# A change to a kernel

A Trainium2 kernel in raw Bass. Each change is traced through the code before it is run; then its result is given, and at the end why.

## The inputs

From the reference program:

~~~python
D_MODEL = 1024
BATCH = 1
SEQ = 256
DEPTH = 2
GRID_W = 64
CTX_LEN = 256
EPS = 1e-6
N_MOD = 6
HEAD_DIM = 64
N_Q_HEADS = 8
N_KV_HEADS = 2
Q_PER_KV = N_Q_HEADS // N_KV_HEADS
WINDOW = 128
ATTN_BLOCK = 128
BAND = 3 * ATTN_BLOCK
ROPE_BASE = 10000.0
FNET_GROUPS = 4
FNET_GROUP_DIM = 128
FNET_WIDTH = FNET_GROUPS * FNET_GROUP_DIM
HYENA_WIDTH = 512
HYENA_ORDER = 2
SHORT_CONV = 3
FILTER_EMB = 33
FILTER_BANDS = (FILTER_EMB - 1) // 2
FILTER_HIDDEN = 64
DECAY_TARGET = 1e-2
FAST_DECAY_PCT = 0.3
SLOW_DECAY_PCT = 1.5
ATTN_WIDTH = N_Q_HEADS * HEAD_DIM
KV_WIDTH = N_KV_HEADS * HEAD_DIM
N_BRANCHES = 3
Q_OFF = 0
K_OFF = Q_OFF + ATTN_WIDTH
V_OFF = K_OFF + KV_WIDTH
F_OFF = V_OFF + KV_WIDTH
H_OFF = F_OFF + FNET_WIDTH
G_OFF = H_OFF + (HYENA_ORDER + 1) * HYENA_WIDTH
IN_WIDTH = G_OFF + N_BRANCHES * D_MODEL
N_EXPERTS = 16
N_GROUPS = 4
EXPERTS_PER_GROUP = N_EXPERTS // N_GROUPS
TOP_K = 2
EXPERT_FF = 1024
EXPERT_BLOCK = 128
~~~

The reference program's inputs, by name, type and shape:

~~~text
x: float32 [1, 256, 1024]
c: float32 [1, 1024]
ctx: float32 [1, 256, 1024]
c_ctx: float32 [1024]
w_mod: float32 [2, 1024, 6144]
b_mod: float32 [2, 6144]
norm_mix: float32 [2, 1024]
norm_ffn: float32 [2, 1024]
w_in: float32 [2, 1024, 5888]
attn_sink: float32 [2, 8]
conv_w: float32 [2, 3, 1536]
conv_b: float32 [2, 1536]
filt_w1: float32 [2, 33, 64]
filt_b1: float32 [2, 64]
filt_freq: float32 [2, 64]
filt_w2: float32 [2, 64, 64]
filt_b2: float32 [2, 64]
filt_w3: float32 [2, 64, 2048]
hyena_bias: float32 [2, 2, 512]
w_branch_attn: float32 [2, 512, 1024]
w_branch_fnet: float32 [2, 512, 1024]
w_branch_hyena: float32 [2, 512, 1024]
w_out: float32 [2, 1024, 1024]
w_router: float32 [1024, 16]
b_router: float32 [16]
w_exp_gate: float32 [2, 16, 1024, 1024]
w_exp_up: float32 [2, 16, 1024, 1024]
w_exp_down: float32 [2, 16, 1024, 1024]
norm_final: float32 [1024]
~~~

## The kernel

This version passes the check below. Parts that the changes do not touch are left out, as marked.

~~~python
from contextlib import ExitStack
import concourse.bass as bass
from concourse import mybir
F32 = mybir.dt.float32
F32R = mybir.dt.float32r
I32 = mybir.dt.int32
ALU = mybir.AluOpType
ACT = mybir.ActivationFunctionType
AX = mybir.AxisListType
P = 128
D = 1024
KB = D // P
SEQ = 256
DEPTH = 2
HD = 64
NH = 8
# ... lines 17 to 20 left out
CH = 512
SLOT = KB * CH
# ... lines 23 to 25 left out
MOD_BANK = 7
# ... lines 27 to 36 left out
C_ID, C_TRI, C_ONE = 0, 128, 256
# ... lines 38 to 121 left out
        for half in range(2):
# ... lines 123 to 141 left out
GROUPS = [(l, part) for l in range(DEPTH) for part in range(3)]
SCALE_ROWS = [(2, 3), (), (0, 1)]
BIAS_LOADS = [4 + len(SCALE_ROWS[part]) for _, part in GROUPS]
UNITS_BEFORE = [0, KB, 5 * KB, 6 * KB]
RIDES = [{(br, "g", k): 1 for br in range(3) for k in range(8)}
         | {(br, "b", k): 1 for br in range(3) for k in (1, 3, 5)[:3 if br < 2 else 2]},
         {(k // 8, "g", k % 8): 1 for k in range(2, 24, 3)}]
OPENING = [("filter", 0, 0), ("unit", 0), ("unit", 1), ("filter", 0, 1), ("unit", 2), ("unit", 3), ("filter", 0, 2),
# ... lines 150 to 156 stand in the diff
    for l in range(DEPTH):
        for g in range(FILTER_STEPS if l else 0):
            jobs += [(n, "dve") for n in filter_jobs(l, g)]
        jobs += plan_jobs(l)
    order = [n for n, _ in jobs]
    taker = dict(jobs)
# ... lines 163 to 167 left out
    def w_in(l, name, n, cols):
        o = W_OFF[name] + n * CH
        return A["w_in"][l, :, o:o + cols].rearrange("(k p) n -> p k n", p=P)
    mix = []
    layer_start = []
    for l in range(DEPTH):
        layer_start.append(len(mix))
        last = tokens_of(l)[-1]
        for c in ("v", "x1", "x2", "q", "kv", "f"):
            mix.append((("in", l, c), w_in(l, c, 0, 256 if c == "kv" else CH), ("in", l, c, 3 if c == "kv" else last)))
        for br, (g, wb) in enumerate((("ga", "w_branch_attn"), ("gf", "w_branch_fnet"), ("gh", "w_branch_hyena"))):
            mix.append((("g", l, br, 0), w_in(l, g, 0, CH), ("g", l, br, 0, last)))
            mix.append((("g", l, br, 1), w_in(l, g, 1, CH), ("g", l, br, 1, last)))
            mix.append((("b", l, br), A[wb][l].rearrange("(k p) n -> p k n", p=P), ("b", l, br, 1, last)))
        for n in range(2):
            mix.append((("o", l, n), A["w_out"][l, :, n * CH:(n + 1) * CH].rearrange("(k p) n -> p k n", p=P),
                        ("o", l, n, last)))
    slot_at, loads, base_loads, n_mix = {}, [0] * N_RAW, [], 0
    for l in range(DEPTH):
        until = layer_start[l + 1] if l + 1 < DEPTH else len(mix)
# ... lines 188 to 198 left out
    with ctx:
        def sb(name, shape, dt=F32):
            return ctx.enter_context(nc.sbuf_tensor(name, shape, dt))
        def sem(name):
            return ctx.enter_context(nc.semaphore(name))
        bank = [ctx.enter_context(nc.psum_tensor(f"bank{i}", [P, 512], F32)) for i in range(8)]
# ... lines 205 to 211 left out
        work = sb("work", [P, 8192])
        mixed_at = -(-nc.sbuf_base // 32) * 32
        mixed = sb("mixed", [P, 7168])
# ... lines 215 to 223 left out
        M = 3 * SLOT
# ... lines 225 to 266 left out
        conv_w = [mixed[:, at:at + 2048].rearrange("p (j n) -> p j n", j=4) for at in (5120, 3072)]
        qrow = work[:, 6144:8192].rearrange("p (t n) -> p t n", t=4)
        got_a = lent(0, 4096).rearrange("p (i n) -> p i n", i=4)
        got_b = lent(4096, 4096).rearrange("p (i n) -> p i n", i=4)
        qT = mixed[:, 0:2048].rearrange("p (j n) -> p j n", j=4)
        yhT = mixed[:, 0:2048].rearrange("p (j n) -> p j n", j=4)
        kT = mixed[:, 2048:2560]
        vrow = mixed[:, 2560:3072].rearrange("p (t n) -> p t n", t=4)
        yaT = mixed[:, 3072:5120].rearrange("p (j n) -> p j n", j=4)
        frow = mixed[:, 3072:5120].rearrange("p (t n) -> p t n", t=4)
        yfT = mixed[:, 5120:7168].rearrange("p (j n) -> p j n", j=4)
        branch_T = [yaT, yfT, yhT]
        xs = mixed[:, 0:2048].rearrange("p (i n) -> p i n", i=2)
        place = mixed[:, 0:512].rearrange("p (t n) -> p t n", t=4)
        slot_no = mixed[:, 512:640]
        silu = mixed[:, 4096:5120].rearrange("p (i n) -> p i n", i=2)
        hexp = mixed[:, 5120:6144].rearrange("p (i n) -> p i n", i=2)
        ys = work[:, 2048:4096].rearrange("p (i n) -> p i n", i=2)
        over_xT = work[:, 0:1024].rearrange("p (k n) -> p k n", k=KB)
        over_hT = hT_flat[:, 0:1024].rearrange("p (k n) -> p k n", k=KB)
        def parts(name, shape, at):
            return nc.alloc_sbuf_tensor_at(name, shape, F32R, offset=at)
# ... lines 289 to 294 left out
        unit_first = [ring[:, 3 * HALF:4 * HALF], work[:, 0:UNIT], work[:, UNIT:2 * UNIT], work[:, 2 * UNIT:3 * UNIT],
                      hT_flat[:, 0:UNIT], hT_flat[:, UNIT:2 * UNIT], ring[:, 4 * HALF:5 * HALF],
                      ring[:, 5 * HALF:6 * HALF]]
        unit_ride = [work[:, 6144:6144 + UNIT], work[:, 0:UNIT], work[:, UNIT:2 * UNIT]]
        final_w = mixed[:, 2048:3072]
        final_rows = mixed[:, 0:2048].rearrange("p (i n) -> p i n", i=2)
        m_hi = parts("m_hi", [P, 4, 2 * CH], ring_at + 4 * 2 * SLOT)
        m_lo = parts("m_lo", [P, 2 * SLOT], ring_at)
        hT_hi = parts("hT_hi", [P, KB, 512], hT_at)
        hT_lo = parts("hT_lo", [P, 4, KB, P], x_at)
        branch_hi = parts("branch_hi", [P, 4, 512], ring_at + 4 * (M + 4096))
        branch_lo = [parts(f"branch_lo{br}", [P, 4, 512], mixed_at + 4 * at) for br, at in enumerate((3072, 5120, 0))]
        mT_lo = parts("mT_lo", [P, 4, KB, P], ring_at + 4 * M)
        o_hi = parts("o_hi", [P, 4, 2 * CH], ring_at + 4 * (M + 8192))
        c_raw = sb("c_raw", [P, 2, KB])
        c_act = sb("c_act", [P, KB, 2])
        wr = sb("wr", [P, KB, NE])
        br_bc = sb("br_bc", [P, NE])
# ... lines 313 to 318 stand in the diff
        minus_sink = att[:, 0, 0, :]
        top, minus_top, row_sum, inv_row = (att[:, 1, i, :].rearrange("p (i g) -> p i g", g=2) for i in range(4))
        rt = mixed[:, 6144:7168].rearrange("p (i n) -> p i n", i=16)
        rt4 = sb("rt4", [P, 8, 16])
        rt1 = sb("rt1", [P, 8, 4])
        w_tok = sb("w_tok", [P, 2, 4])
        idx_tok = sb("idx_tok", [P, 2, 4], I32)
        tok_id = sb("tok_id", [P, 4], I32)
        idx_exp = sb("idx_exp", [P, NE], I32)
        idx_over = sb("idx_over", [P, 1], I32)
        most = sb("most", [P, 1], I32)
        pace = fcol[:, 0, 0:2]
        idx_beyond = c_raw[:, 0, :].rearrange("p (i t) -> p i t", i=2).bitcast(I32)
        spec_dram = nc.dram_tensor("spec_dram", (DEPTH, P, 2 * 5 * HY), F32, kind="Internal").ap()
        x_dram = nc.dram_tensor("x_dram", (P * 2, D), F32, kind="Internal").ap()
        mod_dram = nc.dram_tensor("mod_dram", (DEPTH, 2, 6, D), F32, kind="Internal").ap()
        hp_dram = nc.dram_tensor("hp_dram", (DEPTH * 2, SEQ + 2, 3 * HY), F32, kind="Internal").ap()
        ys_dram = nc.dram_tensor("ys_dram", (P * NE, D), F32, kind="Internal").ap()
        ys_over = [nc.dram_tensor(f"ys_over{l}", (P * NE * OVER_BLOCKS[l], D), F32, kind="Internal").ap()
                   for l in range(DEPTH)]
        h2_of = [nc.dram_tensor(f"h2_dram{l}", (P * len(tokens_of(l)), D), F32, kind="Internal").ap() for l in range(DEPTH)]
        row_tok_of = [nc.dram_tensor(f"row_tok{l}", (P * ROWS_PER_PART, 1), I32, kind="Internal").ap()
                      for l in range(DEPTH)]
# ... lines 342 to 345 left out
        c_ready = sem("c_ready")
# ... lines 347 to 350 left out
        mod_made = sem("mod_made")
        mm_done = sem("mm_done")
        act_took = sem("act_took")
        dve_took = sem("dve_took")
# ... lines 355 to 366 left out
        filt_loaded = [sem(f"filt_loaded{i}") for i in range(DEPTH)]
        taps_loaded = [sem(f"taps_loaded{i}") for i in range(DEPTH)]
# ... lines 369 to 385 left out
        fcol_loaded = sem("fcol_loaded")
# ... lines 387 to 433 left out
        def group_stage(g):
            at = 2048 if g else 4608
# ... lines 436 to 443 left out
        def unit_src(u):
            l, part = GROUPS[u // KB]
# ... lines 446 to 453 left out
        def quarter_w(l, name, e, q):
            rows = slice(2 * P * q, 2 * P * (q + 1))
# ... lines 456 to 458 left out
        def quarter(key, q):
            cols = 256 if key[0] == "in" and key[2] == "kv" else CH
            at = slot_at[key][0] * SLOT + q * 2 * cols
# ... lines 462 to 488 left out
        def _(sp):
# ... lines 490 to 493 left out
            def conv_weights(l, c):
# ... lines 495 to 497 left out
                sp.dma_start(w[:, 0:3, :], A["conv_w"][l, :, c * HY:(c + 1) * HY].partition_broadcast(P)).then_inc(loaded, 16)
                sp.dma_start(w[:, 3, :], A["conv_b"][l, c * HY:(c + 1) * HY].partition_broadcast(P)).then_inc(loaded, 16)
# ... lines 500 to 513 left out
            for dst, src in filter_weights(0):
                sp.dma_start(dst, src).then_inc(filt_loaded[0], 16)
            for u in range(KB):
# ... lines 517 to 521 left out
                if u == 3:
                    sp.dma_start(const[:, :], A["k_const"]).then_inc(const_loaded, 16)
            owner[3] = (unit_used, 1)
            n = 0
            for l in range(DEPTH):
                until = layer_start[l + 1] if l + 1 < DEPTH else len(mix)
                while n < until:
                    key, src, last = mix[n]
# ... lines 530 to 535 left out
                    for half in range(2):
                        wait_place(2 * s + half)
                        part = slice(half * k2, (half + 1) * k2)
                        sp.dma_start(dst[:, part, :], src[:, part, :]).then_inc(slot_loaded[2 * s + half], 16)
# ... lines 540 to 607 left out
        def _(pool):
            def rows_of(l, j):
                return mod_dram[l, :, j, :].partition_broadcast(P)
            small = [
                (wr[:, :, :], A["w_router"].rearrange("(k p) e -> p k e", p=P)),
                (br_bc[:, :], A["b_router"].partition_broadcast(P)),
                (sink[:, :, :], A["attn_sink"].partition_broadcast(P)),
                (tok_id[:, :], A["k_tok"]),
            ]
            def bias_rows(g):
                l, part = GROUPS[g]
# ... lines 619 to 633 stand in the diff
                                   group_stage(g)[0][32 * j:32 * j + 2, :]).then_inc(mod_stored, 16)
            def load_unit(l, u):
                dst, loaded, _ = unit_at(u)
                if u >= UNITS_BEFORE[l + 1] + 3:
                    pool.wait_ge(unit_used, u - 2)
                pool.dma_start(dst, unit_src(u)).then_inc(loaded, 16)
            pool.dma_start(x[:, 0:2, :], A["x"][0].rearrange("(t p) n -> p t n", p=P)).then_inc(x_loaded, 16)
            pool.dma_start(x[:, 2:4, :], A["ctx"][0].rearrange("(t p) n -> p t n", p=P)).then_inc(x_loaded, 16)
            bias_rows(0)
            for dst, src in small:
                pool.dma_start(dst, src).then_inc(small_loaded, 16)
# ... lines 645 to 649 left out
            for l in range(DEPTH):
# ... lines 651 to 662 left out
            for l in range(DEPTH):
# ... lines 664 to 666 left out
                pool.dma_start(four, A["k_four"]).then_inc(four_loaded, 16)
# ... lines 668 to 670 left out
                u0, u1 = UNITS_BEFORE[l + 1], UNITS_BEFORE[l + 2]
# ... lines 672 to 674 left out
                pool.dma_start(hy_bias, A["hyena_bias"][l].partition_broadcast(P)).then_inc(bias_loaded, 16)
                pool.wait_ge(mm_done, DONE[("pv", l, T[-1], NH // NKV - 1)])
# ... lines 677 to 693 left out
                if len(T) > 2:
                    pool.dma_start(x[:, 2:4, :], A["ctx"][0].rearrange("(t p) n -> p t n", p=P)).then_inc(x_loaded, 16)
# ... lines 696 to 721 left out
                for e in range(1, NE + 2):
# ... lines 723 to 728 left out
                    if e == 2 and l + 1 < DEPTH:
                        pool.wait_ge(dve_took, TAKEN[("tot", l)])
                        for dst, src in filter_weights(l + 1):
                            pool.dma_start(dst, src).then_inc(filt_loaded[l + 1], 16)
                        for dst, src in tap_weights(l + 1):
                            pool.dma_start(dst, src).then_inc(taps_loaded[l + 1], 16)
# ... lines 735 to 776 left out
                if l + 1 < DEPTH:
# ... lines 778 to 785 left out
            pool.dma_start(final_w, A["norm_final"].partition_broadcast(P)).then_inc(final_loaded, 16)
            pool.wait_ge(final_loaded, 16)
        @block.scalar
        def _(act):
            took = [0]
            def take(name):
                assert taker[name] == "act" and TAKEN[name] == took[0] + 1, name
                took[0] += 1
                act.wait_ge(mm_done, DONE[name])
# ... lines 795 to 803 stand in the diff
                for k, tb in enumerate(tbs):
                    ready(k)
                    dump = [hrow[:, i, :] for i in range(2)]
                    if k >= len(dump):
                        act.wait_ge(squared, SQUARES[ph] + k + 1 - len(dump))
                    nc.scalar.activation(dump[k % len(dump)], x[:, tb, :], ACT.Square,
                                         accum_out=stat[:, 0, k:k + 1]).then_inc(squared, 1)
            def square_of(ph, k, tb, out):
                nc.scalar.activation(out, x[:, tb, :], ACT.Square, accum_out=stat[:, 0, k:k + 1]).then_inc(squared, 1)
            def root(ph, at, nt, n=0):
                act.wait_ge(var_ready, ROOTS[ph] + n + 1)
                nc.scalar.activation(stat[:, 2, at:at + nt], stat[:, 1, at:at + nt], ACT.Sqrt).then_inc(root_ready, 1)
# ... lines 816 to 833 left out
            def high_parts(l, tb, half, name, out_sem):
                act.wait_ge(mm_done, DONE[name])
                b = bank[(DONE[name] - 1) % N_BANK]
                nc.scalar.activation(hT_hi[:, 4 * half:4 * half + 4, tb * P:(tb + 1) * P],
                                     b[:, :].rearrange("p (k n) -> p k n", k=4), ACT.Copy).then_inc(out_sem, 1)
            def transposed(l, tb):
                for half in range(2):
                    b = take(("hT", l, 1, tb, half))
# ... lines 842 to 847 left out
            def filter_step(l, g):
                if g < 2:
                    rows = slice(0, 64 if g == 0 else P)
                    act.wait_ge(sin_in, 2 * l + g + 1)
                    nc.scalar.activation(hid[l][rows, 2 + g, :], hid[l][rows, 0, :], ACT.Sin).then_inc(sin_out, 1)
# ... lines 853 to 868 left out
            for l in range(DEPTH):
# ... lines 870 to 885 left out
                for c, name in enumerate(("v", "x1", "x2")):
                    ahead = split_high(("in", l, ("x1", "x2", "q")[c]))
                    begin, end = (len(T) - 1, len(T)) if c == 0 else (0, len(T) // 2)
                    for k, tb in enumerate(T):
# ... lines 890 to 898 left out
                        act.wait_ge(act_took, took[0])
# ... lines 900 to 959 left out
                for br in range(3):
                    for n in range(2):
# ... lines 962 to 970 left out
                        if n == 0:
# ... lines 972 to 974 left out
                            else:
                                act.wait_ge(act_took, TAKEN[("yhT", l, T[-1])])
                                act.wait_ge(dve_took, TAKEN[("pv", l, T[-1], NH // NKV - 1)])
# ... lines 978 to 1023 left out
                def gate(e):
# ... lines 1025 to 1030 left out
                    for n in range(2):
                        nc.scalar.activation(silu[:, n, :], bank[2 + 2 * n][:, :], ACT.Silu).then_inc(silu_done, 1)
# ... lines 1033 to 1068 left out
                with act.If(busiest > P):
                    with act.Fori(0, OVER_BLOCKS[l] * NE) as k:
# ... lines 1071 to 1076 left out
                        for n in range(2):
                            t = nc.scalar.activation(silu[:, n, :], bank[2 + 2 * n][:, :], ACT.Silu)
                        t.then_inc(o["s"], 1)
                        act.wait_ge(o["ht"], k + 1)
                        for half in range(2):
                            t = nc.scalar.activation(over_hT[:, 4 * half:4 * half + 4, :],
                                                     bank[6 + half][:, :].rearrange("p (k n) -> p k n", k=4), ACT.Copy)
                        t.then_inc(o["he"], 1)
                    act.wait_ge(o["d"], OVER_BLOCKS[l] * NE)
                if l + 1 < DEPTH:
# ... lines 1087 to 1093 left out
                for k, tb in enumerate(T):
                    act.wait_ge(got_loaded[k], 32 * (l + 1))
                    nc.scalar.activation(got_a[:, k, :], got_a[:, k, :], ACT.Copy, scale=w_tok[:, 0, k:k + 1])\
# ... lines 1097 to 1100 left out
        def _(dve):
            steps = [0]
            took = [0]
            def link(ins):
                steps[0] += 1
                ins.then_inc(dve_step, 1)
                dve.wait_ge(dve_step, steps[0])
            def take(name):
                assert taker[name] == "dve" and TAKEN[name] == took[0] + 1, name
                took[0] += 1
                dve.wait_ge(mm_done, DONE[name])
                return bank[(DONE[name] - 1) % N_BANK]
            def TT(o, a, b, op):
                return nc.vector.tensor_tensor(o, a, b, op)
            def modulation(g):
                part = GROUPS[g][1]
# ... lines 1117 to 1136 stand in the diff
                link(nc.vector.tensor_scalar(h1, h0, INV_2PI, MAGIC, ALU.mult, ALU.add))
                link(nc.vector.tensor_scalar(h1, h1, -MAGIC, None, ALU.add))
                for part in TWO_PI:
                    link(nc.vector.scalar_tensor_tensor(out=h0, in0=h1, scalar=-part, in1=h0, op0=ALU.mult,
                                                        op1=ALU.add))
                nc.vector.tensor_scalar(h0, h0, PI, -PI, ALU.min, ALU.max).then_inc(sin_in, 1)
# ... lines 1143 to 1146 left out
            def taps(l, o):
                pm = filt_pm[l][o]
                dve.wait_ge(taps_loaded[l], 48)
                for sign in (1, 0):
                    for tt in range(2):
                        b = take(("f3", l, o, sign, tt))
# ... lines 1153 to 1158 left out
            def tap_norm(l, o):
                b = take(("fn", l, o))
                nc.vector.reciprocal(rnorm[l], b[:, :]).then_inc(dve_took, 1)
                dve.wait_ge(dve_took, took[0])
            def tap_spectra(l, o):
                for k in range(5):
                    b = take(("fk", l, o, k))
                    TT(made_spectra[l][:, o, k, :], b[:, :], rnorm[l], ALU.mult).then_inc(dve_took, 1)
                    dve.wait_ge(dve_took, took[0])
# ... lines 1168 to 1177 left out
            def inverse_rms(ph, at, nt, n=0):
                cols = slice(at, at + nt)
                s0, s1, s2, s3, s4 = (stat[:, i, cols] for i in range(5))
                dve.wait_ge(squared, SQUARES[ph] + at + nt)
                nc.vector.tensor_scalar(s1, s0, 1.0 / D, EPS, ALU.mult, ALU.add).then_inc(var_ready, 1)
# ... lines 1183 to 1186 left out
                link(nc.vector.tensor_scalar(s4, s4, -0.5, 1.5, ALU.mult, ALU.add))
                link(TT(s3, s3, s4, ALU.mult))
            def split_low(key):
                for q in range(4):
                    dve.wait_ge(split_hi, 4 * SPLIT_NO[key] + q + 1)
                    cols, n = quarter(key, q)
                    TT(m_lo[:, cols], ring[:, cols], high_of(key, q)[:, 0:n].bitcast(F32), ALU.subtract).then_inc(split_lo, 1)
# ... lines 1194 to 1199 stand in the diff
                        inverse_rms(0, 0, 4)
                    filter_step(*what)
                elif kind == "group":
                    modulation(*what)
            dve.wait_ge(small_loaded, N_SMALL)
            def low_parts(l, tb, half, name, lo, in_sem, v):
                b = take(name)
# ... lines 1207 to 1214 left out
            def modulated(row, k, tb):
                link(nc.vector.scalar_tensor_tensor(out=row, in0=x[:, tb, :], scalar=stat[:, 3, k:k + 1],
                                                    in1=A_bc[:, tb // 2, :], op0=ALU.mult, op1=ALU.mult))
                TT(row, row, B_bc[:, tb // 2, :], ALU.add).then_inc(rows_ready, 1)
# ... lines 1219 to 1239 left out
            def combine(l, k, tb):
# ... lines 1241 to 1246 left out
                TT(x[:, tb, :], x[:, tb, :], gb, ALU.add).then_inc(combined, 1)
                dve.wait_ge(combined, T_BEFORE[l] + k + 1)
            def rotate(src, tb, nh, j, dst):
# ... lines 1250 to 1255 left out
                TT(t0, src.rearrange("p (h d) -> p h d", h=nh), cos, ALU.mult).then_inc(dve_step, 1)
                for b in range(2):
                    TT(t1[:, :, :, b, :], s5[:, :, :, 1 - b, :],
                       sin[:, :, b, :].unsqueeze(1).broadcast_to([P, nh, 2, 16]), ALU.mult).then_inc(dve_step, 1)
# ... lines 1260 to 1267 left out
            for l in range(DEPTH):
                T = tokens_of(l)
                nt = len(T)
                def convolve(c):
                    i = 3 * T_BEFORE[l] + c * nt
                    dve.wait_ge(convw_loaded[c % 2], 32 * ((2 * l + c // 2 if c % 2 == 0 else l) + 1))
                    for tb in T:
# ... lines 1275 to 1280 left out
                        TT(zt, zt, conv_w[c % 2][:, 3, :], ALU.add).then_inc(conv_done, 1)
# ... lines 1282 to 1306 left out
                def query(k, tb):
# ... lines 1308 to 1310 left out
                    if tb < 2:
                        rotate(b[:, :], tb, NH, 0, qrow[:, tb, :]).then_inc(dve_took, 1)
                        dve.wait_ge(dve_took, took[0])
                    else:
# ... lines 1315 to 1317 left out
                        dve.wait_ge(dve_took, took[0])
# ... lines 1319 to 1333 left out
                for tb in range(4):
# ... lines 1335 to 1337 left out
                    if tb < 2:
                        rotate(b[:, 0:P], tb, NKV, 1, kdst).then_inc(dve_took, 1)
                        dve.wait_ge(dve_took, took[0])
                    else:
                        nc.vector.tensor_copy(kdst, b[:, 0:P]).then_inc(dve_took, 1)
                        dve.wait_ge(dve_took, took[0])
# ... lines 1344 to 1352 left out
                def row_sums(i):
# ... lines 1354 to 1357 left out
                    TT(inv_sum[:, i % 2, :, :], ident.unsqueeze(1).broadcast_to([P, NKV, P]),
                       inv_row[:, i % 4, :].unsqueeze(2).broadcast_to([P, NKV, P]), ALU.mult).then_inc(sum_ready, 1)
                for i in range(len(pairs) + 3):
                    if i < len(pairs):
# ... lines 1362 to 1367 left out
                        for g in range(NKV):
                            b = take(("sc", l, tb, j, g))
                            nc.vector.tensor_tensor_reduce(P_buf[:, i % 3, g, 0:nk], b[:, 0:nk], m, 1.0, -3.0e38,
                                                           ALU.add, ALU.max, top[:, i % 4, g:g + 1]).then_inc(dve_took, 1)
                        dve.wait_ge(dve_took, took[0])
# ... lines 1373 to 1385 left out
                dve.wait_ge(dve_took, took[0])
                dve.wait_ge(bias_loaded, 16 * (l + 1))
                dve.wait_ge(spec_loaded, 16 * (l + 1))
                for o in range(2):
                    for s in range(nt // 2):
                        for half in range(2):
# ... lines 1392 to 1399 left out
                            dve.wait_ge(dve_took, took[0])
# ... lines 1401 to 1403 left out
                            dve.wait_ge(dve_took, took[0])
                            link(TT(yr, yr, hy_tmp[:, 0, :], ALU.subtract))
                            TT(yi, yi, hy_tmp[:, 1, :], ALU.add).then_inc(spec_ready, 1)
                            dve.wait_ge(spec_ready, 2 * (o * (nt // 2) + s) + half + 1 + 2 * T_BEFORE[l])
                    for s in range(nt // 2):
                        for tt in range(2):
# ... lines 1410 to 1413 left out
                            TT(hy_tmp[:, tt, :], b[:, :], hy_tmp[:, tt, :], ALU.add).then_inc(dve_took, 1)
                            dve.wait_ge(dve_took, took[0])
                            TT(y, hy_tmp[:, tt, :], z[:, tb, 1 + o, :], ALU.mult).then_inc(y_ready, 1)
                        dve.wait_ge(y_ready, 2 * T_BEFORE[l] + o * nt + 2 * (s + 1))
                for br in range(3):
# ... lines 1419 to 1433 left out
                    for n in range(2):
# ... lines 1435 to 1439 left out
                        for tb in T:
# ... lines 1441 to 1447 left out
                            if br == 0:
                                TT(m, b[:, :], gb, ALU.mult).then_inc(dve_took, 1)
                                dve.wait_ge(dve_took, took[0])
                                continue
                            TT(merge_tmp, b[:, :], gb, ALU.mult).then_inc(dve_took, 1)
                            dve.wait_ge(dve_took, took[0])
# ... lines 1454 to 1467 left out
                for k, tb in enumerate(T):
                    for n in range(2):
# ... lines 1470 to 1472 left out
                        TT(xt, xt, out_tmp, ALU.add).then_inc(dve_took, 1)
                        dve.wait_ge(dve_took, took[0])
# ... lines 1475 to 1515 left out
                nc.vector.tensor_scalar(slot_no, b[:, 0:P], 1.0, None, ALU.add).then_inc(dve_took, 1)
                dve.wait_ge(dve_took, took[0])
# ... lines 1518 to 1520 left out
                dve.wait_ge(dve_took, took[0])
                link(nc.vector.scalar_tensor_tensor(out=rt1[:, 5, 0:nt], in0=r16(11)[:, :, 0], scalar=1.0,
                                                    in1=r16(9)[:, :, 0], op0=ALU.add, op1=ALU.mult))
                TT(place[:, 0:nt, :], slot_no.unsqueeze(1).broadcast_to([P, nt, P]),
                   rt1[:, 5, 0:nt].unsqueeze(2).broadcast_to([P, nt, P]), ALU.is_equal).then_inc(placed, 1)
# ... lines 1526 to 1574 left out
                def take_ys(e, par):
# ... lines 1576 to 1578 left out
                    for n in range(2):
                        nc.vector.tensor_copy(ys[:, par, n * CH:(n + 1) * CH], bank[n][:, :]).then_inc(ys_took, 1)
                def hidden(e):
# ... lines 1582 to 1585 left out
                    for n in range(2):
                        TT(hexp[:, n, :], bank[3 + 2 * n][:, :], silu[:, n, :], ALU.mult).then_inc(h_done, 1)
                def low_of(bk, hi, lo, half, par, made, out_sem, v):
                    dve.wait_ge(made, v)
                    part = slice(4 * half, 4 * half + 4)
                    TT(lo[:, par, part, :], bk[:, :].rearrange("p (k n) -> p k n", k=4),
                       hi[:, par, part, :].bitcast(F32), ALU.subtract).then_inc(out_sem, 1)
# ... lines 1593 to 1647 left out
                for k, tb in enumerate(T):
                    if l + 1 == DEPTH or tb not in late_rows(l + 1):
                        combine(l, k, tb)
                if l + 1 < DEPTH:
# ... lines 1652 to 1658 left out
        def _(pe):
            at = [0]
            def begin(*name):
                i = at[0]
                assert order[i] == name, (order[i], name)
                if i >= N_BANK:
                    old = order[i - N_BANK]
                    pe.wait_ge(act_took if taker[old] == "act" else dve_took, TAKEN[old])
                at[0] += 1
                return bank[i % N_BANK]
            def mm(o, a, b, first, last):
                return nc.tensor.matmul(o, a, b, start=first, stop=last)
            def turn(dst, src, n):
                for j in range(n):
                    ins = nc.tensor.transpose(dst[:, j * P:(j + 1) * P], src[:, j * P:(j + 1) * P], ident)
                return ins
            unit = [0]
            def modulation():
                u = unit[0]
                unit[0] += 1
                g, k = u // KB, u % KB
                src, loaded, v = unit_at(u)
# ... lines 1681 to 1690 stand in the diff
            def ride(l, br, kind, at):
                if (br, kind, at) in RIDES[l]:
                    modulation()
            def taps(l, o):
                pe.wait_ge(hid_ready, l + 1)
                pe.wait_ge(taps_loaded[l], 48)
                for sign in (1, 0):
                    for tt in range(2):
                        b = begin("f3", l, o, sign, tt)
                        mm(b[:, :], hid[l][:, 3 - sign, tt * P:(tt + 1) * P], w3[l][:, o, :], True, True).then_inc(mm_done, 1)
            def tap_norm(l, o):
                pe.wait_ge(abs_ready, 4 * l + 2 * o + 2)
                b = begin("fn", l, o)
                for tt in range(2):
                    ins = mm(b[:, :], ones, filt_abs[l][o][1][:, tt, :], tt == 0, tt == 1)
                ins.then_inc(mm_done, 1)
            def tap_spectra(l, o):
                for k, (blk, sign) in enumerate(((FR0, 0), (FR1, 0), (FIZ, 1), (FI1, 1), (FRN, 0))):
                    b = begin("fk", l, o, k)
                    for tt in range(2):
                        ins = mm(b[:, :], dft[:, tt, blk, :], filt_pm[l][o][:, sign, tt, :], tt == 0, tt == 1)
                    ins.then_inc(mm_done, 1)
            def filter_step(l, g):
                if g == 0:
                    pe.wait_ge(filt_loaded[l], 64)
                    b = begin("fl", l, 1)
                    mm(b[0:64, 0:SEQ], w1[l], feats[l], True, True).then_inc(mm_done, 1)
                elif g == 1:
                    pe.wait_ge(sin_out, 2 * l + 1)
                    b = begin("fl", l, 2)
                    mm(b[:, 0:SEQ], w2[l], hid[l][0:64, 2, :], True, True).then_inc(mm_done, 1)
                elif g in (2, 3):
                    taps(l, g - 2)
                elif g in (4, 6):
                    if l == 0 and g == 4:
                        pe.wait_ge(const_loaded, 16)
# ... lines 1727 to 1732 stand in the diff
                elif kind == "filter":
                    filter_step(*what)
            pe.wait_ge(small_loaded, N_SMALL)
            for l in range(DEPTH):
                T = tokens_of(l)
                nt = len(T)
                Lb = NE * l
                def turn_row(p, k, tb, row):
                    pe.wait_ge(rows_ready, ROWS_AT[l, p] + k + 1)
                    for half in range(2):
                        b = begin("hT", l, p, tb, half)
                        turn(b, row[:, half * 512:(half + 1) * 512], 4).then_inc(mm_done, 1)
                def part_products(b, lo, tb, key, q, last):
# ... lines 1746 to 1748 left out
                    for k in range(2):
# ... lines 1750 to 1753 left out
                        mm(b[:, 0:c], th, wh, kk == 0, False)
                        mm(b[:, 0:c], th, wl, False, False)
                        ins = mm(b[:, 0:c], tl, wh, False, kk == KB - 1)
# ... lines 1757 to 1760 left out
                def project(key, names, tbs, lo=hT_lo, ready=None):
                    n0 = 4 * SPLIT_NO[key]
                    if ready is None:
                        banks = [begin(*n) for n in names]
# ... lines 1765 to 1818 left out
                for i in range(len(pairs) + 3):
                    if i < len(pairs):
# ... lines 1821 to 1823 left out
                        for g, b in enumerate(both):
                            rows = slice(g * HD, (g + 1) * HD)
# ... lines 1826 to 1891 left out
                for k, tb in enumerate(T):
                    pe.wait_ge(merged_ready, 2 * T_BEFORE[l] + nt + k + 1)
                    for half in range(2):
                        b = begin("mT", l, tb, half)
                        turn(b, merged[:, tb, half * 512:(half + 1) * 512], 4).then_inc(mm_done, 1)
                def logits(tb):
                    pe.wait_ge(act_took, TAKEN[("hT", l, 1, tb, 1)])
                    b = begin("r", l, tb)
                    for k in range(KB):
                        ins = mm(b[:, 0:NE], hT[:, k, tb * P:(tb + 1) * P], wr[:, k, :], k == 0, k == KB - 1)
                    ins.then_inc(mm_done, 1)
                for k in range(nt + 2):
                    if k < nt:
                        tb = T[k]
                        pe.wait_ge(dve_took, TAKEN[("mT", l, tb, 1)])
                        for n in range(2):
                            b = begin("o", l, n, tb)
# ... lines 1909 to 1915 left out
                b = begin("slots", l)
                mm(b[:, 0:P], ones, tri, True, True).then_inc(mm_done, 1)
                pe.wait_ge(sel_ready, l + 1)
                b = begin("cnt", l)
                sel = rt[:, 9, :]
                w16 = nt * NE
                for k in range(nt):
                    ins = mm(b[:, k * NE:w16], ones if k else tri, sel[:, 0:w16 - k * NE], k == 0, k == nt - 1)
                ins.then_inc(mm_done, 1)
                b = begin("tot", l)
                for k in range(nt):
                    ins = mm(b[:, 0:NE], ones, sel[:, k * NE:(k + 1) * NE], k == 0, k == nt - 1)
                ins.then_inc(mm_done, 1)
# ... lines 1929 to 1935 stand in the diff
                        pe.wait_ge(xs_loaded[par], 16 * ((NE // 2 - 1 + par) * l + e // 2 + par))
                    else:
                        pe.wait_ge(xs_loaded[par], (e - par) * 8 + 16 * ((NE // 2 - 1 + par) * l + par))
                    pe.wait_ge(h_done, e * 2 + 2 * Lb)
                    for half in range(2):
                        turn_rows_of(bank[2 + half], xs[:, par, half * 512:(half + 1) * 512]).then_inc(xt_mm, 1)
                def place_first():
                    pe.wait_ge(placed, l + 1)
                    for half in range(2):
                        for j in range(4):
                            for k in range(nt):
                                rows = h2row[k][:, half * 512:(half + 1) * 512]
                                s4 = rows.rearrange("p (q i k) -> p q k i", q=2, k=2)
                                ins = mm(bank[2 + half][:, j * P:(j + 1) * P], s4[:, j // 2, j % 2, :], place[:, k, :],
                                         k == 0, k == nt - 1)
                        ins.then_inc(xt_mm, 1)
                def turn_rows_of(dst, src):
                    s4 = src.rearrange("p (q i k) -> p q k i", q=2, k=2)
# ... lines 1954 to 1956 left out
                def product(bk, hi, lo, e, p, par):
                    pe.wait_ge(lo_done, ready_at(e, p) + Wb)
                    i = position(e, p) % N_SPLIT
                    for k in range(2):
                        kk = 2 * (p % 4) + k
                        first = p % 4 == 0 and k == 0
                        for n in range(2):
                            cols = slice(k * D + n * CH, k * D + (n + 1) * CH)
                            mm(bk[n][:, :], hi[:, par, kk, :], w_hi[:, i, cols], first, False)
                            mm(bk[n][:, :], hi[:, par, kk, :], w_lo[:, i, cols], False, False)
                        for n in range(2):
                            cols = slice(k * D + n * CH, k * D + (n + 1) * CH)
                            ins = mm(bk[n][:, :], lo[:, par, kk, :], w_hi[:, i, cols], False, p % 4 == 3 and k == 1)
# ... lines 1970 to 1981 left out
                def turn_h(e):
                    for half in range(2):
# ... lines 1984 to 1986 left out
                        turn_rows_of(bank[6 + half], hexp[:, half, :]).then_inc(ht_mm, 1)
# ... lines 1988 to 2039 left out
def _constants():
# ... lines 2041 to 2069 left out
    for half, pos in ((0, t // 64), (1, t % 64)):
# ... lines 2071 to 2082 left out
    scale = 1.0 / math.sqrt(256 * 128)
# ... lines 2084 to 2119 left out
~~~

## The check

Each version is built for the chip and then run in the instruction-level simulator with its race detector on. The run must end, and the outputs must be finite and agree with the reference within bounds. A version can fail by a data race, a semaphore race, a deadlock, NaN or inf, wrong values, a read of memory that it has not written, or a refusal by the build. The simulator fills memory that was never written with NaN and refuses most reads of bytes that still belong to an earlier tile.

## Change 1, to the kernel above

~~~diff
--- before.py
+++ after.py
@@ -150,7 +150,7 @@
            ("filter", 0, 3), ("unit", 4), ("unit", 5), ("filter", 0, 4), ("unit", 6), ("unit", 7), ("group", 0),
            ("filter", 0, 5), ("filter", 0, 6), ("filter", 0, 7)]
 def hybrid_kernel(nc, A, out):
-    jobs = []
+    jobs = [(("fc",), "dve")]
     for kind, *what in OPENING:
         if kind == "filter":
             jobs += [(n, "dve") for n in filter_jobs(*what)]
@@ -313,6 +313,8 @@
         sink = sb("sink", [P, DEPTH, NH])
         fcols = sb("fcols", [P, 3 * DEPTH + 1])
         fcol = fcols[:, 0:3 * DEPTH].rearrange("p (l i) -> p l i", l=DEPTH)
+        frows = mixed[0:3 * DEPTH, 3072:3072 + P].rearrange("p (h n) -> p h n", h=2)
+        frow_id = mixed[0:3 * DEPTH, 3200:3200 + 3 * DEPTH]
         side = fcols[:, 3 * DEPTH:]
         stat = sb("stat", [P, 5, 4])
         att = sb("att", [P, 2, 6, NH])
@@ -619,15 +621,15 @@
                 bias, scale = group_stage(g)
                 for j in range(4):
                     c = 4 * part + j
-                    pool.dma_start(bias[32 * j:32 * j + 2, :], A["b_mod"][l, c * CH:(c + 1) * CH].partition_broadcast(2))\
+                    pool.dma_start(bias[32 * j:32 * (j + 1), :], A["b_mod"][l, c * CH:(c + 1) * CH].partition_broadcast(32))\
                         .then_inc(mod_bias_loaded, 16)
                     if j in SCALE_ROWS[part]:
                         norm_g = A["norm_ffn" if part else "norm_mix"][l, (c % 2) * CH:(c % 2 + 1) * CH]
-                        pool.dma_start(scale[32 * j:32 * j + 2, :], norm_g.partition_broadcast(2))\
+                        pool.dma_start(scale[32 * j:32 * (j + 1), :], norm_g.partition_broadcast(32))\
                             .then_inc(mod_bias_loaded, 16)
             def store_group(g):
                 l, part = GROUPS[g]
-                pool.wait_ge(mod_made, 4 * (g + 1))
+                pool.wait_ge(mod_made, g + 1)
                 for j in range(4):
                     c = 4 * part + j
                     pool.dma_start(mod_dram[l, :, c // 2, (c % 2) * CH:(c % 2 + 1) * CH],
@@ -795,9 +797,10 @@
                 return bank[(DONE[name] - 1) % N_BANK]
             act.dma_start(c_raw[:, 0, :], A["c"].rearrange("o (p k) -> p (o k)", p=P)).then_inc(c_loaded, 16)
             act.dma_start(c_raw[:, 1, :], A["c_ctx"].rearrange("(p k) -> p k", p=P)).then_inc(c_loaded, 16)
+            act.dma_start(frow_id, A["k_const"][0:3 * DEPTH, C_ID:C_ID + 3 * DEPTH]).then_inc(fcol_loaded, 16)
             for i, name in enumerate(("filt_b1", "filt_freq", "filt_b2")):
-                for rows in (slice(0, 64), slice(64, P)):
-                    act.dma_start(fcol[rows, :, i], A[name].rearrange("l h -> h l")).then_inc(fcol_loaded, 16)
+                for half in range(2):
+                    act.dma_start(frows[DEPTH * i:DEPTH * (i + 1), half, :], A[name]).then_inc(fcol_loaded, 16)
             act.wait_ge(c_loaded, 32)
             nc.scalar.activation(c_act[:, :, :], c_raw[:, :, :].rearrange("p s k -> p k s"), ACT.Silu).then_inc(c_ready, 1)
             def squares(ph, tbs, ready):
@@ -1117,20 +1120,17 @@
                 rows, scale = group_stage(g)
                 dve.wait_ge(unit_used, KB * (g + 1))
                 dve.wait_ge(mod_bias_loaded, 16 * sum(BIAS_LOADS[:g + 1]))
-                for j in range(4):
-                    at = slice(32 * j, 32 * j + 2)
-                    ins = TT(rows[at, :], bank[MOD_BANK][at, :], rows[at, :], ALU.add)
-                    if j in SCALE_ROWS[part]:
-                        link(ins)
-                        ins = nc.vector.scalar_tensor_tensor(out=rows[at, :], in0=rows[at, :], scalar=1.0,
-                                                             in1=scale[at, :], op0=ALU.add, op1=ALU.mult)
-                    ins.then_inc(mod_made, 1)
+                ins = TT(rows, bank[MOD_BANK][:, :], rows, ALU.add)
+                if SCALE_ROWS[part]:
+                    link(ins)
+                    at = slice(32 * SCALE_ROWS[part][0], 32 * (SCALE_ROWS[part][-1] + 1))
+                    ins = nc.vector.scalar_tensor_tensor(out=rows[at, :], in0=rows[at, :], scalar=1.0,
+                                                         in1=scale[at, :], op0=ALU.add, op1=ALU.mult)
+                ins.then_inc(mod_made, 1)
             def hidden_layer(l, n):
                 rows = slice(0, 64 if n == 0 else P)
                 b = take(("fl", l, n + 1))
                 h0, h1 = hid[l][rows, 0, :], hid[l][rows, 1, :]
-                if n == 0:
-                    dve.wait_ge(fcol_loaded, 96)
                 nc.vector.tensor_scalar(h0, b[rows, 0:SEQ], fcol[rows, l, 2 * n:2 * n + 1], fcol[rows, l, 1:2],
                                         ALU.add, ALU.mult).then_inc(dve_took, 1)
                 dve.wait_ge(dve_took, took[0])
@@ -1194,6 +1194,9 @@
                     yield
             link(nc.vector.memset(side[0:64, :], 1.0))
             link(nc.vector.memset(side[64:P, :], -1.0))
+            b = take(("fc",))
+            nc.vector.tensor_copy(fcol, b[:, 0:3 * DEPTH].rearrange("p (i l) -> p l i", l=DEPTH)).then_inc(dve_took, 1)
+            dve.wait_ge(dve_took, took[0])
             for kind, *what in OPENING:
                 if kind == "filter":
                     if what == [0, 5]:
@@ -1681,10 +1684,11 @@
                 if u == 0:
                     pe.wait_ge(c_ready, 1)
                 if k == 0 and g:
-                    pe.wait_ge(mod_made, 4 * g)
+                    pe.wait_ge(mod_made, g)
                 pe.wait_ge(loaded, v)
                 for j in range(4):
-                    ins = nc.tensor.matmul(bank[MOD_BANK][32 * j:32 * j + 2, :], c_act[:, k, :],
+                    ins = nc.tensor.matmul(bank[MOD_BANK][32 * j:32 * (j + 1), :],
+                                           c_act[:, k, :].unsqueeze(1).broadcast_to([P, 16, 2]),
                                            src[:, j * CH:(j + 1) * CH], start=k == 0, stop=k == KB - 1,
                                            tile_position=(0, 32 * j))
                 ins.then_inc(unit_used, 1)
@@ -1727,6 +1731,9 @@
                     tap_norm(l, g // 6)
                 else:
                     tap_spectra(l, g // 7)
+            pe.wait_ge(fcol_loaded, 16 * 7)
+            b = begin("fc")
+            mm(b[:, 0:3 * DEPTH], frows.rearrange("p h n -> p (h n)"), frow_id, True, True).then_inc(mm_done, 1)
             for kind, *what in OPENING:
                 if kind == "unit":
                     modulation()
@@ -1929,7 +1936,7 @@
                 for i in (2, 3):
                     old = [n for n in order[:DONE[("tot", l)]] if (DONE[n] - 1) % N_BANK == i][-1]
                     pe.wait_ge(act_took if taker[old] == "act" else dve_took, TAKEN[old])
-                pe.wait_ge(mod_made, 4 * UNITS_BEFORE[l + 2] // KB)
+                pe.wait_ge(mod_made, UNITS_BEFORE[l + 2] // KB)
                 Wb = l * PER_LAYER
                 def turn_xs(e, par):
                     if isinstance(e, int):
~~~

### Trace

1. The hunks in order.
 - Jobs: `jobs` starts with `("fc",)`, taken by dve, so every later job moves one place in the PSUM rotation.
 - Names: `frows` = mixed[0:6, 3072:3200] and `frow_id` = mixed[0:6, 3200:3206].
 - Pool: bias and scale DMAs fill 32 rows per quadrant, and `store_group` waits `mod_made` at g+1.
 - Scalar queue: one `frow_id` DMA and six row DMAs on `fcol_loaded`.
 - Vector, modulation: one add over 128 partitions, at most one scale step, one `mod_made` increment. The `fcol_loaded` wait at 96 goes.
 - Vector, opening: take `fc` and copy to `fcol`.
 - PE, modulation: 32 output rows per tile, stationary broadcast to [P,16,2], wait `mod_made` at g.
 - PE, opening: wait 112, then the `fc` matmul.
 - PE, expert phase: `mod_made` wait without the factor 4.

2. Does `fcol_loaded` reach its target? The scalar queue issues one DMA for `frow_id`, then 3 names times 2 halves, each +16. The total is 7*16 = 112, and PE waits `16 * 7`. The full total is awaited, so no partial set of completions can satisfy it. The DMAs sit ahead of `act.wait_ge(c_loaded, 32)` and follow no wait in the printed function, so PE cannot starve them.

3. Is the transposition right? `frows[2*i:2*i+2, half, :]` receives A[name], shape [2, 64], so row 2i+l holds layer l of name i, twice along 128 columns. The matmul gives lhsT.T @ rhs: lhsT is [6,128], rhs is the 6x6 corner of `k_const` at C_ID = 0, so bank[p, 2i+l] = frows[2i+l, p]. The copy reads `"p (i l) -> p l i"` with l=2 and lands at fcol[p, l, i]. For p=70, i=1, l=1: bank column 3, row 3, half 1, n=6, that is filt_freq[1,6], the value which the old load placed there. All 128 partitions and all six columns are written, and `side` is column 6, untouched.

4. Are the operands of `fc` legal? K=6 at partition 0, M=128, N=6, fp32 in and fp32 into PSUM, start and stop both True. The PSUM page of the Trainium skill says that a first_mm matmul overwrites what it writes, so bank 0 columns 0 to 5 are defined. The vector copy has one PSUM input and an SBUF output, 4-byte elements. Both are allowed.

5. Do the job orders agree on both sides? order[0] is `("fc",)`. PE calls `begin("fc")` just ahead of the OPENING loop, so i=0, bank 0, with no older tenant. The filter's first job `("fl",0,1)` becomes i=1. On the vector side `take(("fc",))` has TAKEN 1 with took 0, ahead of its OPENING loop. It waits mm_done 1, and PE increments once. Later numbers come from DONE and TAKEN, which are derived from the list.

6. Does the rotated placement break fixed bank use in the expert phase? `place_first` writes banks 2 and 3. Ahead of it the loop `for i in (2, 3)` searches for the last tenant in the new order, so that guard moves with the shift. `placed` is also incremented by dve after its slots take. How banks 0, 1, 4, 5 and 6 are guarded towards `tot`, and the hand-back to layer 1, stand in lines left out. Nothing printed ties them to a particular rotation.

7. Does the removed wait in `hidden_layer` leave a stale read of `fcol`? Its reader is a vector instruction. The copy increments dve_took and dve then waits `dve.wait_ge(dve_took, took[0])` before entering OPENING. The Vector page warns that the drain alone does not make a same-engine read safe; here a semaphore wait stands between, so the read is ordered. The old wait covered the DMAs, and now PE's wait at 112 does so.

8. Who else owns mixed[0:6, 3072:3206]? `conv_w[1]` spans 3072 to 5120, and yaT and frow come later. The group 0 staging begins at 4608, inside `conv_w[1]`, so a load into that window has to come after group 0, whose units PE issues behind the `fc` matmul. The wait inside `conv_weights` is in lines left out. Units 0 to 7 go to ring, work and hT_flat, none of it mixed. The placement of the filter's opening weights is also unprinted, so an overlap there cannot be shown.

9. Does the 32-row modulation compute the same rows? The index of [16,2] is 2a+s, so output row m of a quadrant uses stream m%2. Rows 32j and 32j+1 are c and c_ctx, which is what `store_group` reads. For j=3 the output starts at partition 96 and the tile position is (0,96), in agreement with the output's quadrant. M is 32 and N 512, one full bank. The tiles of the four j lie in separate column groups and quadrants, with one row tile, so the row-tile collision does not arise. k=0 starts and k=7 stops. The zero step is on a free dimension of the stationary operand, and dim 0 remains partitions.

10. Is each byte of the wide vector add defined? Four bias DMAs cover rows 0 to 127, the matmuls cover all 128 rows of bank 7, and 512 columns each. Part 0 scales rows 64:128, with scale loaded for j=2,3; part 2 scales 0:64, with j=0,1; part 1 skips. BIAS_LOADS still counts 6, 4, 6, because the number of DMAs is unchanged. `link` orders add before scale. Both SBUF inputs start in the same quadrant, since rows and scale share `at`.

11. Are the `mod_made` targets consistent? Group g ends at g+1. PE at k=0, g=1 waits 1 (formerly 4); at g=5 it waits 5. `store_group(5)` waits 6, the final total. The expert wait gives 40//8 = 5 for layer 0 and 48//8 = 6 for layer 1, formerly 20 and 24. With the single increment on the last vector instruction, is the add also finished? Where a scale step exists, `link` has already waited on the add.

12. Does the widening touch new bytes unsafely? The group staging columns are 4608 on for g=0 and 2048 on otherwise; the added rows lie in the same columns, where the tenants kT, vrow and conv_w span all partitions. The waits which protect rows 0 and 1 from those tenants protect the rest. The next bias DMA follows `mod_made` on the pool queue through `store_group`.

13. Weighing: counts, layouts and banks agree. The riskiest new access is `frows` in a borrowed part of mixed; on the printed lines it closes through PE's wait at 112 and the `fc` matmul preceding every unit. The remaining doubts are unprinted tenants of that window, and whether the builder takes the three-dimensional stationary operand. The forecast is a pass.

Verdict before the run: it passes the check (chance of passing: 73 in 100).

### Result

The version was refused by the build.

~~~text
AssertionError: matmul: the stationary operand (lhsT) lowers to [[16, 128], [0, 16], [1, 2]], which must be a [K, M] pattern with exactly one free dimension (got 3 dims including the partition dim); slice or rearrange lhsT so its free dims merge (the compiler back end: "RHS AP can only have one free dimension")
  line 2124, in kernel: hybrid_kernel(nc, aps, out)
  line 1661, in hybrid_kernel: @block.tensor
  line 1739, in _: modulation()
  line 1690, in modulation: ins = nc.tensor.matmul(bank[MOD_BANK][32 * j:32 * (j + 1), :],
~~~

## Trying a fix

The message rejects the stationary operand of `modulation`. `c_act[:, k, :]` holds 2 adjacent elements of a 16-element row; `.unsqueeze(1).broadcast_to([P, 16, 2])` lowers to `[[16, 128], [0, 16], [1, 2]]`. Merging the free dims needs the outer step to be 1 * 2 = 2, but it is 0, while lhsT may have exactly one free dimension. Step 13 left this only as a doubt. The broadcast line that the change added set it off. A repair must supply 32 defined stationary columns in one free dim, columns 0 and 1 being the two streams of k, since `store_group` reads only rows 32j and 32j+1. A contiguous window does so once `c_act` is three copies long, with less room than 32 columns per k. `frows` in the `fc` matmul merges to 128 contiguous columns, so that operand stands.

~~~diff
--- before.py
+++ after.py
@@ -308,5 +308,5 @@
         o_hi = parts("o_hi", [P, 4, 2 * CH], ring_at + 4 * (M + 8192))
         c_raw = sb("c_raw", [P, 2, KB])
-        c_act = sb("c_act", [P, KB, 2])
+        c_act = sb("c_act", [P, 3 * KB, 2])
         wr = sb("wr", [P, KB, NE])
         br_bc = sb("br_bc", [P, NE])
@@ -803,5 +803,7 @@
                     act.dma_start(frows[DEPTH * i:DEPTH * (i + 1), half, :], A[name]).then_inc(fcol_loaded, 16)
             act.wait_ge(c_loaded, 32)
-            nc.scalar.activation(c_act[:, :, :], c_raw[:, :, :].rearrange("p s k -> p k s"), ACT.Silu).then_inc(c_ready, 1)
+            for i in range(3):
+                t = nc.scalar.activation(c_act[:, KB * i:KB * (i + 1), :], c_raw[:, :, :].rearrange("p s k -> p k s"), ACT.Silu)
+            t.then_inc(c_ready, 1)
             def squares(ph, tbs, ready):
                 for k, tb in enumerate(tbs):
@@ -1689,5 +1691,5 @@
                 for j in range(4):
                     ins = nc.tensor.matmul(bank[MOD_BANK][32 * j:32 * (j + 1), :],
-                                           c_act[:, k, :].unsqueeze(1).broadcast_to([P, 16, 2]),
+                                           c_act[:, k:k + 16, :].rearrange("p k s -> p (k s)"),
                                            src[:, j * CH:(j + 1) * CH], start=k == 0, stop=k == KB - 1,
                                            tile_position=(0, 32 * j))
~~~

The window is 32 contiguous elements, and its end at k=7 is 23 of 24 pairs. Its first pair is unchanged; the other rows get finite sums that nobody stores. The last activation carries the single `c_ready` increment, as `mm_done` covers earlier matmuls, so the target stays 1. New risks are 128 more bytes per partition against an unprinted SBUF total, and left-out users of `c_act`. The refusal may also have hidden a race over the borrowed `frows` window. A pass is more likely than not. Chance of passing: 74 in 100.

The patched version was refused by the build.

~~~text
AssertionError: ran out of SBUF while allocating tensor idx_exp (dt.int32[128, 16]); need 64B, have 16B (base=229328, top=229344)
  line 2126, in kernel: hybrid_kernel(nc, aps, out)
  line 329, in hybrid_kernel: idx_exp = sb("idx_exp", [P, NE], I32)
  line 201, in sb: return ctx.enter_context(nc.sbuf_tensor(name, shape, dt))
~~~

### A second try, on top of the first

The first fault is gone by its cause, but the first patch fell short on space: the build stops in the allocations before it reaches any matmul. Growing `c_act` from 16 to 48 columns added 128 bytes per partition. At `idx_exp` the base is 229328 and the top 229344, so 16 bytes remain where 64 are needed; without the growth 144 remained. A repair must supply the 32-column window with no new bytes. `c_act` can keep its 16 columns directly ahead of the router weights `wr` in one tensor, at the old total of 144 columns. The window of k then covers columns 2k to 2k+31, at most 45. Its first pair is unchanged, and its tail reads finite weights into unstored rows. As `wr` arrives by a pool DMA, PE must await `small_loaded` before unit 0.

~~~diff
--- before.py
+++ after.py
@@ -308,6 +308,7 @@
         o_hi = parts("o_hi", [P, 4, 2 * CH], ring_at + 4 * (M + 8192))
         c_raw = sb("c_raw", [P, 2, KB])
-        c_act = sb("c_act", [P, 3 * KB, 2])
-        wr = sb("wr", [P, KB, NE])
+        c_wr = sb("c_wr", [P, 2 * KB + KB * NE])
+        c_act = c_wr[:, 0:2 * KB].rearrange("p (k s) -> p k s", s=2)
+        wr = c_wr[:, 2 * KB:2 * KB + KB * NE].rearrange("p (k e) -> p k e", e=NE)
         br_bc = sb("br_bc", [P, NE])
         sink = sb("sink", [P, DEPTH, NH])
@@ -803,7 +804,5 @@
                     act.dma_start(frows[DEPTH * i:DEPTH * (i + 1), half, :], A[name]).then_inc(fcol_loaded, 16)
             act.wait_ge(c_loaded, 32)
-            for i in range(3):
-                t = nc.scalar.activation(c_act[:, KB * i:KB * (i + 1), :], c_raw[:, :, :].rearrange("p s k -> p k s"), ACT.Silu)
-            t.then_inc(c_ready, 1)
+            nc.scalar.activation(c_act[:, :, :], c_raw[:, :, :].rearrange("p s k -> p k s"), ACT.Silu).then_inc(c_ready, 1)
             def squares(ph, tbs, ready):
                 for k, tb in enumerate(tbs):
@@ -1686,4 +1685,5 @@
                 if u == 0:
                     pe.wait_ge(c_ready, 1)
+                    pe.wait_ge(small_loaded, N_SMALL)
                 if k == 0 and g:
                     pe.wait_ge(mod_made, g)
@@ -1691,5 +1691,5 @@
                 for j in range(4):
                     ins = nc.tensor.matmul(bank[MOD_BANK][32 * j:32 * (j + 1), :],
-                                           c_act[:, k:k + 16, :].rearrange("p k s -> p (k s)"),
+                                           c_wr[:, 2 * k:2 * k + 32],
                                            src[:, j * CH:(j + 1) * CH], start=k == 0, stop=k == KB - 1,
                                            tile_position=(0, 32 * j))
~~~

The space total returns to that of the version which allocated fully, and the stationary operand has one free dimension of 32. The added wait cannot deadlock: the pool queue issues the small loads after DMAs with no wait between them in the printed lines. It also orders the `wr` write before every window read. The remaining risks are a left-out writer of `wr`, and a hidden race over the `frows` window, which no run has tested yet. Chance of passing: 77 in 100.

The patched version passed the check.

The patched version passes, which confirms both the single-dimension window and the space total. The run of the first patch had not shown "The first fault is gone", since that build stopped in the allocations, ahead of any matmul. The patch cures the fault. Unit 0 now waits for the small loads, since every window reads columns of `wr`, and rows 2 to 31 of each quadrant no longer repeat the two streams. That no left-out line rewrites `wr` was assumed. It was not run on a chip.

## Why change 1 failed

The rule that decides the case comes from the message: a matmul's lhsT must be a [K, M] pattern with exactly one free dimension. Before the change `c_act[:, k, :]` met it, with two adjacent elements.

The first try met a second rule, a space limit: the named tensors share one allotment per partition, and a tensor that grows pushes the later ones towards its top. Placing the 16 columns of `c_act` next to `wr` gives the window its length without growth.

On a chip. The build refuses this version, so no program exists and nothing reaches a chip.

The trace in hindsight. Step 9 went wrong. It examined the right operand and closed it with "The zero step is on a free dimension of the stationary operand, and dim 0 remains partitions." That tests the partition rule only; how many free dimensions the operand may have was assumed. Step 13 named the doubt, "whether the builder takes the three-dimensional stationary operand", and still forecast a pass. The other printed stationary operands offered a contrast: `hi[:, par, kk, :]` and `s4[:, j // 2, j % 2, :]`, whose indexing leaves a single free dimension, and `frows.rearrange("p h n -> p (h n)")`, flattened by hand before use. That contrast points at the rule without stating it.

Step 4 held for `frows`: its halves are 64 apart with 64 elements each, so they merge. Step 12's claim that the waits protecting two rows protect all 32 was asserted for tenants whose waits it did not quote; the patched version, which keeps those DMAs, raised no race there.

To carry over. When a change gives a matmul's stationary operand a new view, write out its [step, count] list and check that the free dimensions merge into one, since this builder accepts only one there. A step-0 repeat of an inner run of more than one element, as `unsqueeze(...).broadcast_to(...)` makes here, cannot merge.
